# A change to a kernel

A Trainium2 kernel in Tile. Each change is traced through the code before it is run; then its result is given, and at the end why.

## The inputs

From the reference program:

~~~python
D_MODEL = 1024
BATCH = 1
SEQ = 256
DEPTH = 2
CHUNK = 64
Q_BLOCK = 128
EPS = 1e-6
NEG = -1e30
FOX_HEADS = 4
FOX_DIM = 64
DIFF_HEADS = 4
DIFF_QK = 64
DIFF_V = 2 * DIFF_QK
MLA_HEADS = 4
MLA_NOPE = 64
MLA_ROPE = 32
MLA_V = 64
MLA_Q_RANK = 256
MLA_KV_RANK = 128
ROPE_THETA = 10000.0
D_FF = 2816
CONV_W = 3
MIX_WIDTH = FOX_HEADS * FOX_DIM + DIFF_HEADS * DIFF_V + MLA_HEADS * MLA_V
IN_SIZES = (FOX_HEADS * FOX_DIM, FOX_HEADS * FOX_DIM, FOX_HEADS * FOX_DIM, FOX_HEADS,
            DIFF_HEADS * 2 * DIFF_QK, DIFF_HEADS * 2 * DIFF_QK, DIFF_HEADS * DIFF_V,
            MLA_Q_RANK, MLA_KV_RANK, MLA_ROPE)
IN_COLS = sum(IN_SIZES)
RET_HEAD_DIM = 128
RET_WIDTH = D_MODEL // 2
RET_HEADS = RET_WIDTH // RET_HEAD_DIM
HGRN_HEAD_DIM = 128
HGRN_WIDTH = D_MODEL - RET_WIDTH
HGRN_HEADS = HGRN_WIDTH // HGRN_HEAD_DIM
MIX_WIDTH_2 = RET_WIDTH + HGRN_WIDTH
IN_WIDTHS = [RET_WIDTH] * 4 + [HGRN_WIDTH] * 5
IN_COLS_2 = sum(IN_WIDTHS)
RET_CHUNK = 128
HGRN_CHUNK = 64
def setup_inputs(seed=0):
    out = dict(first_inputs(seed))
    for name, value in second_inputs(seed + 1).items():
        if name != "x":
            out[name + "_2"] = value
    return out
def setup_inputs(seed=0):
    import zlib
    import numpy as np
    out = dict(_drawn_inputs(seed))
    spreads = {}
    factors = {'q_norm_g': 8.0,
     'kv_norm_g': 6.026,
     'ret_norm_g_2': 3.542,
     'hgrn_norm_g_2': 3.692,
     'lower_bounds_2': 5.873,
     'norm2_g_2': 2.732,
     'final_norm_g_2': 2.824}
    for name, (base, spread) in spreads.items():
        noise = np.random.default_rng([zlib.crc32(name.encode()), seed]).standard_normal(out[name].shape)
        drawn = base * np.exp(spread * noise) if base else spread * noise
        out[name] = __import__('jax').numpy.asarray(drawn.astype(out[name].dtype))
    for name, factor in factors.items():
        out[name] = (out[name] * factor).astype(out[name].dtype)
    return out
~~~

## The kernel

This version passes the check below. Parts that the changes do not touch are left out, as marked.

~~~python
import math
from contextlib import ExitStack
import numpy as np
import concourse.bass as bass
import concourse.tile as tile
from concourse import mybir
from concourse._compat import with_exitstack
F32 = mybir.dt.float32
F32R = mybir.dt.float32r
U8 = mybir.dt.uint8
AF = mybir.ActivationFunctionType
OP = mybir.AluOpType
AX = mybir.AxisListType
PSUM = bass.MemoryType.PSUM
T = 256
D = 1024
KD = D // 128
DFF = 2816
NEG = -1e30
EPS = 1e-6
BIG = 3.0e38
FENCE = (1, 4)
R_LN1, R_LN2, R_DIFF, R_QN, R_KVN = 0, 16, 32, 34, 38
R_N1, R_N2, R_RET, R_HGRN, R_LB = 40, 56, 72, 80, 88
N_ROWS = 96
def host_constants():
    f = np.float32
    c = {}
    p = np.arange(128)
    t = np.arange(T)
    c["ident"] = np.eye(128, dtype=f)
    c["tri"] = np.stack([(p[:, None] + 128 * m <= t[None, :]) for m in range(2)], 1).astype(f)
    qi = np.concatenate([np.broadcast_to(p[:, None], (128, 128)),
                         np.broadcast_to(128 + p[:, None], (128, 256))], 1)
    ki = np.concatenate([np.broadcast_to(np.arange(128)[None], (128, 128)),
                         np.broadcast_to(t[None], (128, 256))], 1)
    c["fmask"] = np.where(ki <= qi, 0.0, NEG).astype(f)
    cm = (ki // 64) <= (qi // 64)
    c["cmask"] = np.where(cm, 0.0, NEG).astype(f)
    slopes = (2.0 ** (-8.0 * np.arange(1, 5, dtype=f) / 4)).astype(f)
    dist = np.abs(qi - ki).astype(f)
    c["alibi"] = np.stack([np.where(cm, -slopes[h] * dist, f(NEG)) for h in range(4)], 1).astype(f)
    inv = (1.0 / (10000.0 ** (np.arange(16, dtype=f) / 16))).astype(f)
    ang = (t.astype(f)[:, None] * inv[None]).astype(f)
    cos, sin = np.cos(ang).astype(f), np.sin(ang).astype(f)
    rp = np.concatenate([cos, cos, -sin, sin], 1).reshape(2, 128, 64).transpose(1, 0, 2)
    c["rope_a"] = np.stack([rp, rp * f(96.0 ** -0.5)], 1).astype(f)
    inv = (10000.0 ** (-np.arange(64, dtype=np.float64) / 64)).astype(f)
    ang = (t.astype(f)[None, :] * inv[p % 64][:, None]).astype(f).astype(np.float64)
    sgn = np.where(p < 64, -1.0, 1.0)[:, None]
    c["rope_b"] = np.stack([np.cos(ang), np.sin(ang) * sgn], 1).astype(f)
    c["perm"] = (p[:, None] == (p[None, :] + 64) % 128).astype(f)
    lg = np.log1p(-(2.0 ** (-5.0 - np.arange(4))))
    e = np.abs(np.arange(384)[None, :] - 128 - p[:, None])
    c["decay"] = np.stack([np.exp(lg[h] * e) * 128.0 ** -0.5 for h in range(4)], 1).astype(f)
    c["level"] = np.stack([(p[:, None] // (2 * h) == p[None, :] // (2 * h)) & (p[:, None] // h != p[None, :] // h)
                           for h in (1, 2, 4, 8, 16, 32, 64)], 1).astype(f)
    c["iota32"] = np.broadcast_to(np.arange(32, dtype=f), (128, 32))
    return {k: np.ascontiguousarray(v) for k, v in c.items()}
def halves(n=2):
    return [(slice(i * 128, i * 128 + 128)) for i in range(n)]
def interleave(dense, chain):
    active, step, ready = [], 0, None
    chain = list(chain)
    if dense:
        ready = dense[0][0](0)
    while step < len(dense) or active or chain:
        active = [g() for n, g in chain if n == step] + active
        chain = [(n, g) for n, g in chain if n > step]
        active = [g for g in active if next(g, StopIteration) is not StopIteration]
        if step < len(dense):
            now = ready
            if step + 1 < len(dense):
                ready = dense[step + 1][0](step + 1)
            dense[step][1](now)
        step += 1
class Net:
    def __init__(self, ctx, tc, a):
        self.ctx, self.tc, self.nc, self.a = ctx, tc, tc.nc, a
        self.C = self.pool(ctx, "consts")
        self.S = self.pool(ctx, "small", 8)
        self.pa = self.pool(ctx, "pacc", 4, space=PSUM)
        self.pm = self.pool(ctx, "pmm", 4, space=PSUM)
        self.n = 0
    def pool(self, ctx, name, bufs=1, **kw):
        return ctx.enter_context(self.tc.tile_pool(name=name, bufs=bufs, reuse_waits="tile", **kw))
    def nm(self, s):
        self.n += 1
        return f"{s}_{self.n}"
    def til(self, P, shape, tag, bufs=1, dt=F32):
        return P.tile(shape, dt, tag=tag, name=self.nm(tag), bufs=bufs)
    def acc(self):
        return self.pa.tile([128, 512], F32, tag="acc", name=self.nm("acc"))
    def mm(self):
        return self.pm.tile([128, 512], F32, tag="mm", name=self.nm("mm"))
    def small(self, n, tag="sm"):
        return self.S.tile([128, n], F32, tag=f"{tag}{n}", name=self.nm("sm"))
    def col(self, r):
        return self.pc[:, r:r + 1]
    def ring(self, ctx, name, size, **kw):
        self.RAW, self.ring_size, self.ring_next = self.pool(ctx, name, **kw), size, 0
    def raw(self, src, kc, n):
        t = self.RAW.tile([128, kc, n], F32, tag=f"raw{self.ring_next % self.ring_size}", name=self.nm("raw"))
        self.ring_next += 1
        self.nc.sync.dma_start(t, src)
        return t
    def split_w(self, src, kc, n, step=0, P=None):
        raw = self.raw(src, kc, n)
        with ExitStack() as st:
            if FENCE[0] <= step < FENCE[1]:
                for ins in self.fence:
                    st.enter_context(self.tc.issue_after(ins))
            return self.split_parts(raw, kc, n, P)
    def split_parts(self, raw, kc, n, P):
# ... lines 115 to 117 left out
        def part(j):
            if P is not None:
                return self.til(P, [128, u, n], "w", 8, F32R)
            self.w_next += 1
            return self.W.tile([128, u, n], F32R, tag=f"w{self.w_next % self.w_size}", name=self.nm("w" + j))
        for i in range(2):
            h, l = part("h"), part("l")
            r = raw[:, i * u:i * u + u]
            nc.scalar.copy(h, r)
            nc.vector.tensor_sub(l, r, h.bitcast(F32))
            parts.append((h, l))
        return lambda k: (parts[k // u][0][:, k % u], parts[k // u][1][:, k % u])
    def split_x(self, h, l, src, scale=None):
        nc = self.nc
        if scale is None:
            nc.scalar.copy(h, src)
            nc.vector.tensor_sub(l, src, h.bitcast(F32))
        else:
            nc.scalar.activation(h, src, AF.Copy, scale=scale)
            nc.vector.scalar_tensor_tensor(l, src, scale, h.bitcast(F32), OP.mult, OP.subtract)
    def mm_T(self, out, w, ft, x, kc=8):
        nc = self.nc
        for k in range(kc):
            wh, wl = w(k)
            xh, xl = x(k)
            a, b = wh[:, ft * 128:ft * 128 + 128], wl[:, ft * 128:ft * 128 + 128]
            nc.tensor.matmul(out, lhsT=a, rhs=xh, start=k == 0, stop=False)
            nc.tensor.matmul(out, lhsT=a, rhs=xl, start=False, stop=False)
            nc.tensor.matmul(out, lhsT=b, rhs=xh, start=False, stop=k == kc - 1)
    def mm_tok(self, out, x, m, w, c0, n, start, stop):
        nc = self.nc
        (wh, wl), (xh, xl) = w, x
        a, b = xh[:, m * 128:m * 128 + 128], xl[:, m * 128:m * 128 + 128]
        nc.tensor.matmul(out, lhsT=a, rhs=wh[:, c0:c0 + n], start=start, stop=False)
        nc.tensor.matmul(out, lhsT=a, rhs=wl[:, c0:c0 + n], start=False, stop=False)
        nc.tensor.matmul(out, lhsT=b, rhs=wh[:, c0:c0 + n], start=False, stop=stop)
    def item_T(self, w_in, c0, X, done):
        def run(w):
            ps = self.acc()
            for ft in range(2):
                self.mm_T(ps[:, ft * T:ft * T + T], w, ft, X)
            done(ps)
        return [(lambda step: self.split_w(w_in[:, c0:c0 + 256].rearrange("(k p) c -> p k c", p=128), 8, 256, step),
                 run)]
    def items_tok(self, w_in, c0, n, X, done, whole=False):
        acc = []
        def weights(kk, step):
            return self.split_w(w_in[kk * 512:kk * 512 + 512, c0:c0 + n].rearrange("(k p) c -> p k c", p=128), 4, n,
                                step)
        def item(kk):
            def run(w):
                if kk == 0:
                    acc.extend(self.acc() for m in range(2))
                for k in range(4):
                    for m in range(2):
                        self.mm_tok(acc[m][:, :n], X(kk * 4 + k), m, w(k), 0, n, kk + k == 0, kk * 4 + k == 7)
                if kk == 1:
                    done(acc)
            return (lambda step: weights(kk, step), run)
        def run_whole(ws):
            acc.extend(self.acc() for m in range(2))
            for m in range(2):
                for k in range(8):
                    self.mm_tok(acc[m][:, :n], X(k), m, ws[k // 4](k % 4), 0, n, k == 0, k == 7)
            done(acc)
        return [(lambda step: [weights(kk, step) for kk in range(2)], run_whole)] if whole else [item(0), item(1)]
    def rpow(self, ms, k):
        r = self.small(k)
        self.nc.gpsimd.tensor_tensor(r, ms, self.mhalf[:, :k], OP.pow)
        return r
    def token_ms(self, src, junk):
        nc = self.nc
        ss = self.small(2, "ss")
        for n in range(2):
            nc.scalar.activation(junk(n), src[:, n * 512:n * 512 + 512], AF.Square, scale=D ** -0.5,
                                 accum_out=ss[:, n:n + 1])
        ms = self.small(1)
        nc.vector.tensor_scalar(ms, ss[:, 0:1], ss[:, 1:2], None, OP.add)
        return ms
    def token_rstd(self, src, junk):
        ms = self.token_ms(src, junk)
        self.nc.vector.tensor_scalar(ms, ms, EPS, None, OP.add)
        return self.rpow(ms, 1)
    def gain(self, g):
        t = self.G.tile([128, D], F32, tag="g", name=self.nm("gain"), bufs=2)
        self.nc.gpsimd.dma_start(t, bass.AP(tensor=g.tensor, offset=g.offset, ap=[[0, 128], [1, D]]))
        return t
    def norm_T(self, P, g, before=None):
        nc = self.nc
        N = [slice(n * 512, n * 512 + 512) for n in range(2)]
        gb = self.gain(before) if before is not None else None
        g = self.gain(g)
        xs = self.til(P, [128, 2, D], "xs")
        xh = self.til(P, [128, KD, T], "xh", dt=F32R)
        xl = self.til(P, [128, KD, T], "xl", dt=F32R)
        for m in range(2):
            x = self.x[:, m]
            if gb is None:
                r = self.token_rstd(x, lambda n: xs[:, m, N[n]])
                for c in N:
                    nc.vector.scalar_tensor_tensor(xs[:, m, c], x[:, c], r, g[:, c], OP.mult, OP.mult)
            else:
                r1 = self.token_rstd(x, lambda n: self.mm())
                for c in N:
                    nc.vector.tensor_mul(xs[:, m, c], x[:, c], gb[:, c])
                ms = self.token_ms(xs[:, m], lambda n: self.mm())
                nc.vector.tensor_scalar(ms, ms, r1, r1, OP.mult, OP.mult)
                nc.vector.tensor_scalar(ms, ms, EPS, None, OP.add)
                r = self.rpow(ms, 1)
                nc.vector.tensor_mul(r, r, r1)
                for c in N:
                    nc.scalar.activation(x[:, c], xs[:, m, c], AF.Copy, scale=r1)
                    nc.vector.scalar_tensor_tensor(xs[:, m, c], xs[:, m, c], r, g[:, c], OP.mult, OP.mult)
            for kk in range(2):
                ps = self.mm()
                for j in range(4):
                    k = kk * 4 + j
                    nc.tensor.transpose(ps[:, j * 128:j * 128 + 128], xs[:, m, k * 128:k * 128 + 128], self.ident)
                h, l = (z[:, kk * 4:kk * 4 + 4, m * 128:m * 128 + 128] for z in (xh, xl))
                pv = ps.rearrange("p (j t) -> p j t", j=4)
                self.fence = [nc.scalar.copy(h, pv).ins, nc.vector.tensor_sub(l, pv, h.bitcast(F32)).ins]
        return lambda k: (xh[:, k], xl[:, k])
    def setup(self):
        nc, a, C = self.nc, self.a, self.C
        self.x = C.tile([128, 2, D], F32, name="x_res")
        for m in range(2):
            nc.sync.dma_start(self.x[:, m], a["x"][0, m * 128:m * 128 + 128, :])
        self.ident = C.tile([128, 128], F32, name="ident")
        nc.sync.dma_start(self.ident, a["ident"])
        self.mhalf = C.tile([128, 8], F32, name="mhalf")
        nc.vector.memset(self.mhalf, -0.5)
        self.pc = C.tile([128, N_ROWS], F32, name="pcols")
        with ExitStack() as st:
            R = self.pool(st, "rows")
            rows = R.tile([N_ROWS, 128], F32, name="rows")
            for j, (nme, r) in enumerate((("ln1_g", R_LN1), ("ln2_g", R_LN2), ("diff_norm_g", R_DIFF),
                                          ("q_norm_g", R_QN), ("kv_norm_g", R_KVN), ("norm1_g_2", R_N1),
                                          ("norm2_g_2", R_N2), ("ret_norm_g_2", R_RET), ("hgrn_norm_g_2", R_HGRN),
                                          ("lower_bounds_2", R_LB))):
                s = a[nme].rearrange("l (k p) -> (l k) p", p=128)
                (nc.scalar if j % 2 else nc.sync).dma_start(rows[r:r + s.shape[0]], s)
            ps = self.mm()
            nc.tensor.transpose(ps[:, :N_ROWS], rows, self.ident[:N_ROWS, :N_ROWS])
            nc.vector.tensor_copy(self.pc, ps[:, :N_ROWS])
    def const(self, P, name, shape, dt=F32):
        t = P.tile(shape, dt, name=f"c_{name}")
        self.nc.sync.dma_start(t, self.a[name])
        return t
    def setup_a(self, P):
# ... lines 267 to 273 left out
        lam = P.tile([128, 2, 4, 64], F32, name="lam_in")
        for j, nme in enumerate(("lam_q1", "lam_k1", "lam_q2", "lam_k2")):
            s = a[nme]
            q.dma_start(lam[:, :, j, :], bass.AP(tensor=s.tensor, offset=s.offset, ap=[[0, 128], [64, 2], [1, 64]]))
        fb = a["fgate_b"]
        self.fb = P.tile([128, 2, 4], F32, name="fgate_b")
        q.dma_start(self.fb, bass.AP(tensor=fb.tensor, offset=fb.offset, ap=[[0, 128], [4, 2], [1, 4]]))
        pr = P.tile([128, 2, 2, 64], F32, name="lam_pr")
        lv = lam.rearrange("p l (a b) d -> p l a b d", b=2)
        nc.vector.tensor_tensor(pr, lv[:, :, :, 0, :], lv[:, :, :, 1, :], OP.mult)
        sm = P.tile([128, 4], F32, name="lam_s")
        nc.vector.tensor_reduce(sm, pr.rearrange("p l a d -> p (l a) d"), AX.X, OP.add)
        ex = P.tile([128, 4], F32, name="lam_e")
        nc.scalar.activation(ex, sm, AF.Exp)
        exv = ex.rearrange("p (l a) -> p l a", a=2)
        self.lam = P.tile([128, 2], F32, name="lam")
        nc.vector.tensor_sub(self.lam, exv[:, :, 0], exv[:, :, 1])
        self.dg = P.tile([128, 2], F32, name="diff_g")
        for l in range(2):
            li = 0.8 - 0.6 * math.exp(-0.3 * l)
            nc.vector.tensor_scalar(self.lam[:, l:l + 1], self.lam[:, l:l + 1], li, None, OP.add)
            nc.vector.tensor_scalar(self.dg[:, l:l + 1], self.col(R_DIFF + l), 1.0 - li, None, OP.mult)
    def setup_conv(self, P):
        nc, a = self.nc, self.a
        self.cv = P.tile([128, 2, 4, 44], F32, name="conv_cols")
        crow = self.X.tile([44, 2, 4, 128], F32, tag="xs", name="conv_rows")
# ... lines 300 to 304 left out
        ps = self.mm()
        for l in range(2):
            for j in range(4):
                c = (l * 4 + j) * 44
                nc.tensor.transpose(ps[:, c:c + 44], crow[:, l, j, :], self.ident[:44, :44])
        nc.vector.tensor_copy(self.cv.rearrange("p a b c -> p (a b c)"), ps[:, :352])
    def softmax(self, A, ps, bias, tag):
        nc = self.nc
        ns = self.til(A, [128, 384], "ns", 3)
        mx = self.small(2, "mx")
        p = self.til(A, [128, 384], "p" + tag, 4 if tag == "0" else 3)
        rs = self.small(2, "rs")
        for m, (c, n) in enumerate(((0, 128), (128, 256))):
            nc.vector.tensor_tensor_reduce(ns[:, c:c + n], ps[:, c:c + n], bias[:, c:c + n], -1.0, BIG,
                                           OP.add, OP.min, accum_out=mx[:, m:m + 1])
            nc.scalar.activation(p[:, c:c + n], ns[:, c:c + n], AF.Exp, bias=mx[:, m:m + 1], scale=-1.0,
                                 accum_out=rs[:, m:m + 1])
        return p, rs
    def transpose_p(self, A, p):
        nc = self.nc
        ps = self.mm()
        for b in range(3):
            nc.tensor.transpose(ps[:, b * 128:b * 128 + 128], p[:, b * 128:b * 128 + 128], self.ident)
        pt = self.til(A, [128, 384], "pt", 5)
        nc.scalar.copy(pt, ps[:, :384])
        return pt
    def mixer_a(self, i, A, CA):
        nc, a = self.nc, self.a
        w_in = a["w_in"][i]
        X = self.norm_T(self.X, a["ln1_g"][i])
        tile_ = lambda shape, tag, bufs=1, dt=F32: self.til(A, shape, tag, bufs, dt)
        QT = ((0, 128), (128, 256))
        o_pairs = {}
        def pair(k0):
            if k0 not in o_pairs:
                o_pairs[k0] = (self.til(self.X, [128, 2, T], "oh", 3, F32R), self.til(self.X, [128, 2, T], "ol", 3, F32R))
            return o_pairs[k0]
        wq = tile_([128, 2, 384], "wq")
# ... lines 343 to 348 left out
        kT = A.tile([96, 4, T], F32, tag="kT", name=self.nm("kT"))
        qT = A.tile([96, 4, T], F32, tag="qT", name=self.nm("qT"))
        vm, qs = tile_([128, 2, 256], "vm"), tile_([128, 2, 4, 96], "qs")
# ... lines 352 to 409 left out
        dq, dk = tile_([128, 4, T], "dq"), tile_([128, 4, T], "dk")
        def to_sb(dst, scale):
            return lambda ps: nc.scalar.activation(dst.rearrange("p a b -> p (a b)"), ps, AF.Copy, scale=scale)
        def dv_in(acc):
            fin["dv"] = A.tile([128, 2, 512], F32, tag="qT", name=self.nm("dv"))
            for m in range(2):
                nc.scalar.copy(fin["dv"][:, m], acc[m])
        nlf = tile_([128, 2, 4], "nlf")
        def fv_in(acc):
            fin["v"] = tile_([128, 2, 260], "cq")
            for m in range(2):
                nc.vector.tensor_copy(fin["v"][:, m], acc[m][:, :260])
        def fqk_in(name, tag, scale):
            def done(ps):
                dst = fin[name] = tile_([128, 4, T], tag)
                for ft in range(2):
                    for j in range(2):
                        b = slice(64 * j, 64 * j + 64)
                        nc.scalar.activation(dst[b, 2 * ft + j], ps[b, ft * T:ft * T + T], AF.Copy, scale=scale)
            return done
        def gates():
            z, e = tile_([128, 2, 4], "z"), tile_([128, 2, 4], "e")
            nc.vector.tensor_tensor(z, fin["v"][:, :, 256:260], self.fb[:, None, i, :].to_broadcast([128, 2, 4]), OP.add)
            nc.scalar.activation(e, z, AF.Abs)
            nc.scalar.activation(e, e, AF.Exp, scale=-1.0)
            nc.scalar.activation(e, e, AF.Ln, bias=1.0)
            nc.vector.tensor_scalar(z, z, 0.0, None, OP.min)
            nc.vector.tensor_sub(nlf, e, z)
            wc = fin["w"] = self.til(self.X, [128, 2, 4, 128], "xs")
            nc.gpsimd.memset(wc, 0.0)
            for s in range(2):
                for pr in range(2):
                    for j in range(2):
                        base, b = 64 * (1 - j), s * 2 + pr
                        nc.gpsimd.tensor_copy(wc[:, :, b, base + s], nlf[:, :, 2 * pr + j])
                        nc.gpsimd.memset(wc[0:1, 0, b, base + 1 - s:base + 2 - s], -1.0 if s == 0 else 1.0)
            yield
        def forget(pr):
            ps = self.mm()
            for s, dst in ((0, fin["k"]), (1, fin["q"])):
                for m in range(2):
                    nc.tensor.matmul(ps[:, s * T:s * T + T], lhsT=fin["w"][:, m, s * 2 + pr], rhs=self.tri[:, m],
                                     start=m == 0, stop=m == 1)
                for j in range(2):
                    b = slice(64 * (1 - j), 64 * (1 - j) + 64)
                    nc.vector.tensor_copy(dst[b, 2 * pr + j], ps[b, s * T:s * T + T])
            yield from attend(0, pr, lambda h: fin["q"][:, h], lambda h: fin["k"][:, h], self.fmask,
                              lambda m, h: fin["v"][:, m, h * 64:h * 64 + 64])
        def attend(k0, pr, q, k, bias, v):
            hs = (2 * pr, 2 * pr + 1)
            sm = []
            for h in hs:
                ps = self.mm()
                nc.tensor.matmul(ps[:, 0:128], lhsT=q(h)[:, 0:128], rhs=k(h)[:, 0:128], start=True, stop=True)
                nc.tensor.matmul(ps[:, 128:384], lhsT=q(h)[:, 128:256], rhs=k(h), start=True, stop=True)
                sm.append(self.softmax(A, ps, bias, "0"))
            yield
            pts = []
            for p, rs in sm:
                ri = self.small(2)
                nc.vector.reciprocal(ri, rs)
                for m, (c, n) in enumerate(QT):
                    nc.vector.tensor_scalar(p[:, c:c + n], p[:, c:c + n], ri[:, m:m + 1], None, OP.mult)
                pts.append(self.transpose_p(A, p))
            yield
            po = self.mm()
            for kb in range(2):
                for j, h in enumerate(hs):
                    nc.tensor.matmul(po[64 * j:64 * j + 64, kb * 128:T], lhsT=v(kb, h),
                                     rhs=pts[j][:, 2 * kb * 128:2 * kb * 128 + T - kb * 128],
                                     start=kb == 0, stop=kb == 1, tile_position=(0, 64 * j))
            oh, ol = pair(k0)
            self.split_x(oh[:, pr], ol[:, pr], po[:, :T])
        def attend_diff(h):
# ... lines 484 to 489 left out
                P2.append(self.softmax(A, ps, self.alibi[:, h], str(j)))
            yield
            (p1, r1), (p2, r2) = P2
            i1, i2 = self.small(2), self.small(2)
            nc.vector.reciprocal(i1, r1)
            nc.vector.reciprocal(i2, r2)
            nc.vector.tensor_scalar(i2, i2, self.lam[:, i:i + 1], None, OP.mult)
            for m, (c, n) in enumerate(QT):
                nc.vector.tensor_scalar(p2[:, c:c + n], p2[:, c:c + n], i2[:, m:m + 1], None, OP.mult)
                nc.vector.scalar_tensor_tensor(p1[:, c:c + n], p1[:, c:c + n], i1[:, m:m + 1], p2[:, c:c + n],
                                               OP.mult, OP.subtract)
            pt = self.transpose_p(A, p1)
            yield
            while "dv" not in fin:
                yield
            po = self.mm()
            v = lambda m: fin["dv"][:, m, h * 128:h * 128 + 128]
            nc.tensor.matmul(po[:, 0:128], lhsT=pt[:, 0:128], rhs=v(0), start=True, stop=True)
            nc.tensor.matmul(po[:, 128:256], lhsT=pt[:, 128:256], rhs=v(0), start=True, stop=False)
            nc.tensor.matmul(po[:, 128:256], lhsT=pt[:, 256:384], rhs=v(1), start=False, stop=True)
            ss = self.small(2, "ss")
            od = tile_([128, 2, 128], "od", 2)
            for m in range(2):
                nc.scalar.activation(od[:, m], po[:, m * 128:m * 128 + 128], AF.Square, scale=128.0 ** -0.5,
                                     accum_out=ss[:, m:m + 1])
            nc.vector.tensor_copy(od.rearrange("p a b -> p (a b)"), po[:, :T])
            ms = self.small(2)
            nc.vector.tensor_scalar(ms, ss, EPS, None, OP.add)
            r = self.rpow(ms, 2)
            yield
            for m in range(2):
                nc.vector.tensor_scalar(od[:, m], od[:, m], r[:, m:m + 1], None, OP.mult)
            ps = self.mm()
            for m in range(2):
                nc.tensor.transpose(ps[:, m * 128:m * 128 + 128], od[:, m], self.ident)
            oh, ol = pair(2 + h // 2 * 2)
            self.split_x(oh[:, h % 2], ol[:, h % 2], ps[:, :T], self.dg[:, i:i + 1])
        mla = lambda pr: attend(6, pr, lambda h: qT[:, h], lambda h: kT[:, h], self.cmask,
                                lambda m, h: vm[:, m, h * 64:h * 64 + 64])
        dense = self.items_tok(w_in, 2308, 416, X, latent_in, True) + self.items_tok(w_in, 512, 260, X, fv_in)
        dense += self.item_T(w_in, 0, X, fqk_in("q", "fq", 0.125)) + self.item_T(w_in, 256, X, fqk_in("k", "wq", 1.0))
        for half in range(2):
            hs = slice(2 * half, 2 * half + 2)
            dense += self.item_T(w_in, 772 + 256 * half, X, to_sb(dq[:, hs], 0.125))
            dense += self.item_T(w_in, 1284 + 256 * half, X, to_sb(dk[:, hs], 1.0))
        dense += self.items_tok(w_in, 1796, 512, X, dv_in)
        dense += self.items_out(a["w_o"][i], pair, (6, 0, 2, 4))
        interleave(dense, [(1, latent), (3, gates)] + [(4 + pr, lambda pr=pr: mla(pr)) for pr in range(2)] +
                   [(5 + pr, lambda pr=pr: forget(pr)) for pr in range(2)] +
                   [(7 + h, lambda h=h: attend_diff(h)) for h in range(4)] +
                   ([(7, lambda: self.setup_conv(CA))] if i == 0 else []))
    def items_out(self, w, pair, order):
        acc = []
        def weights(k0):
            return self.split_w(w[k0 * 128:k0 * 128 + 256, :].rearrange("(k p) c -> p k c", p=128), 2, D)
        def item(j):
            last = j == len(order) - 2
            ks = order[j:] if last else order[j:j + 1]
            def run(ws):
                if j == 0:
                    acc.extend([self.acc() for n in range(2)] for m in range(2))
                self.tok_block(acc, [(pair(k0), w_) for k0, w_ in zip(ks, ws)], j == 0, last)
            return (lambda step: [weights(k0) for k0 in ks], run)
        return [item(j) for j in range(len(order) - 1)]
    def tok_block(self, acc, blocks, first, last):
# ... lines 555 to 568 left out
    def rope_a_apply(self, A, dst, src, which, m, nh):
        nc = self.nc
        tab = self.rope_a[:, which, m]
        bc = lambda c0, n: tab[:, None, c0:c0 + n].to_broadcast([128, nh, n])
        t = self.til(A, [128, nh, 32], f"rope{nh}", 2)
        nc.vector.tensor_tensor(t[:, :, 0:16], src[:, :, 16:32], bc(32, 16), OP.mult)
        nc.vector.tensor_tensor(t[:, :, 16:32], src[:, :, 0:16], bc(48, 16), OP.mult)
        nc.vector.tensor_tensor(dst, src, bc(0, 32), OP.mult)
        nc.vector.tensor_add(dst, dst, t)
    def ff_a(self, i, A):
        nc, a = self.nc, self.a
        w_up, w_down = a["w_up"][i], a["w_down"][i]
        X = self.norm_T(self.X, a["ln2_g"][i])
        acc = [[self.acc() for n in range(2)] for m in range(2)]
        NB, LAG = DFF // 256, 3
        def up(b):
            ps, y = [], []
            for s in range(2):
# ... lines 587 to 592 left out
                for j in range(2):
                    ft = s * 22 + b * 2 + j
                    cw = lambda r: self.cv[:, i, r, ft:ft + 1]
                    pj, yj = ps[s][:, j * T:j * T + T], y[s][:, j]
                    nc.scalar.activation(yj, pj, AF.Identity, bias=cw(3), scale=cw(2))
                    for d in (1, 2):
                        nc.vector.scalar_tensor_tensor(yj[:, d:], pj[:, :T - d], cw(2 - d), yj[:, d:],
                                                       OP.mult, OP.add)
            hh = self.til(A, [128, 2, T], "hh", LAG + 1, F32R)
            hl = self.til(A, [128, 2, T], "hl", LAG + 1, F32R)
# ... lines 603 to 606 left out
        def weights(b, P=None):
            return self.split_w(w_down[b * 256:b * 256 + 256, :].rearrange("(k p) c -> p k c", p=128), 2, D, P=P)
        H = {}
# ... lines 610 to 616 left out
    def final_norm(self, P, g):
        nc = self.nc
        t = self.til(P, [128, 2, D], "xs")
        nc.gpsimd.dma_start(t[:, 0], bass.AP(tensor=g.tensor, offset=g.offset, ap=[[0, 128], [1, D]]))
        for m in range(2):
            r = self.token_rstd(self.x[:, m], lambda n: t[:, 1, n * 512:n * 512 + 512])
            for n in range(2):
                c = slice(n * 512, n * 512 + 512)
                nc.vector.scalar_tensor_tensor(self.x[:, m, c], self.x[:, m, c], r, t[:, 0, c], OP.mult, OP.mult)
    def setup_b(self, P):
# ... lines 627 to 631 left out
        self.wr = P.tile([128, 2, KD, 16], F32, name="w_router")
        for l in range(2):
            nc.sync.dma_start(self.wr[:, l], self.a["w_router_2"][l].rearrange("(k p) e -> p k e", p=128))
        self.level = P.tile([128, 7, 128], U8, name="level")
        with ExitStack() as s:
            Q = self.pool(s, "level_rows")
# ... lines 638 to 641 left out
        e = P.tile([128, 2, 4], F32, name="lb_e")
# ... lines 643 to 650 left out
        self.lb = P.tile([128, 4], F32, name="lb")
        nc.vector.tensor_add(self.lb, e[:, 0], e[:, 1])
        nc.vector.tensor_sub(self.lb, self.lb, e[:, 0])
        self.omlb = P.tile([128, 4], F32, name="omlb")
        nc.vector.tensor_scalar(self.omlb, self.lb, -1.0, 1.0, OP.mult, OP.add)
    def mixer_b(self, i, A):
        nc, a = self.nc, self.a
        w_in = a["w_in_2"][i]
        X = self.norm_T(self.X, a["norm1_g_2"][i], a["final_g"] if i == 0 else None)
        tile_ = lambda shape, tag, bufs=1, dt=F32: self.til(A, shape, tag, bufs, dt)
        cs = 128.0 ** -0.5
        TS = halves()
        o_pairs = {}
        def pair(k0):
            if k0 not in o_pairs:
                o_pairs[k0] = (self.til(self.X, [128, 2, T], "oh", 3, F32R), self.til(self.X, [128, 2, T], "ol", 3, F32R))
            return o_pairs[k0]
        ZQ, ZK = tile_([128, 2, 4, T], "ZQ"), tile_([128, 2, 4, T], "ZK")
        F = [[tile_([128, 4, T], f"F0{d}") for d in range(2)]]
        q2, ks = tile_([128, 4, T], "q2"), tile_([128, 4, T], "ks")
        AT = tile_([128, 2, 4, T], "AT")
# ... lines 672 to 674 left out
            def done(ps):
                pv = ps.rearrange("p (h t) -> p h t", h=2)
                nc.scalar.activation(F[0][d][:, hs], pv, AF.Sigmoid)
                nc.scalar.activation(ZK[:, 1 - d, hs], pv, AF.Sigmoid, scale=-1.0)
                if i > 0:
                    for h in (2 * half, 2 * half + 1):
                        nc.vector.tensor_scalar(F[0][d][:, h], F[0][d][:, h], self.omlb[:, h:h + 1],
                                                self.lb[:, h:h + 1], OP.mult, OP.add)
                        nc.vector.tensor_scalar(ZK[:, 1 - d, h], ZK[:, 1 - d, h], self.omlb[:, h:h + 1], None,
                                                OP.mult)
            return done
        def q_in(half):
            hs = slice(2 * half, 2 * half + 2)
            def done(ps):
                sg = tile_([128, 512], "sg", 2)
                nc.scalar.activation(sg, ps, AF.Sigmoid)
                nc.gpsimd.tensor_tensor(ks[:, hs], ZK[:, 0, hs], ZK[:, 1, hs], OP.add)
                nc.vector.scalar_tensor_tensor(q2[:, hs].rearrange("p a b -> p (a b)"), ps, cs, sg, OP.mult, OP.mult)
                for d in range(2):
                    nc.vector.tensor_tensor(ZQ[:, d, hs], F[0][d][:, hs], q2[:, hs], OP.mult)
            return done
        def zview(z, off, n, step):
            zz = z.rearrange("p d h t -> p (d h t)")[:, off:off + 1]
            return bass.AP(tensor=zz.tensor, offset=zz.offset,
                           ap=[list(zz.ap[0]), [step + 4 * T, 2], [2 * step, n // (2 * step)], [1, step]])
        def recurrence():
# ... lines 701 to 706 left out
            for j in range(7):
                h_ = 1 << j
                iv = lambda v: v.rearrange("p (n two r) -> p two n r", two=2, r=h_)
                KC = tile_([128, 4, T], "KC", 2)
# ... lines 711 to 728 left out
                if j < 6:
                    f = tile_([128, 2, 4, T >> j + 1], f"F{2 - (j + 1) % 2}")
                    F.append([f[:, d] for d in range(2)])
                    if j == 0:
                        for d in range(2):
                            nc.vector.tensor_tensor(f[:, d].rearrange("p h n -> p (h n)"), Fv[d][:, :, 0],
                                                    Fv[d][:, :, 1], OP.mult)
                    else:
                        fv = fw.rearrange("p d h (n two) -> p d (h n) two", two=2)
                        nc.vector.tensor_tensor(f.rearrange("p d h n -> p d (h n)"), fv[:, :, :, 0], fv[:, :, :, 1],
# ... lines 739 to 741 left out
            for m in range(2):
                ps = self.mm()
                for h in range(4):
                    nc.tensor.matmul(ps[:, h * 128:h * 128 + 128], lhsT=ZK[:, m, h, TS[m]],
                                     rhs=ZQ[:, 1 - m, h, TS[1 - m]], start=True, stop=True)
                nc.scalar.copy(AT[:, m, :, TS[1 - m]], ps.rearrange("p (h t) -> p h t", h=4))
        def recurrence_out():
            o.append(self.til(self.X, [128, 2, 512], "xs"))
            for m in range(2):
                ph = self.mm()
# ... lines 752 to 755 left out
                ss = self.small(1, "ss")
                nc.scalar.activation(o[0][:, m], ph, AF.Square, scale=512.0 ** -0.5, accum_out=ss)
                ms = self.small(1)
                nc.vector.tensor_scalar(ms, ss, EPS, None, OP.add)
                r = self.rpow(ms, 1)
                nc.scalar.activation(o[0][:, m], ph, AF.Copy, scale=r)
            yield
        def recurrence_gate():
            for m in range(2):
                nc.vector.tensor_mul(o[0][:, m], o[0][:, m], val["hg"][:, m])
            yield
            for pr in range(2):
                ps = self.mm()
                oh, ol = pair(4 + 2 * pr)
                for j in range(2):
                    for m in range(2):
                        nc.tensor.transpose(ps[:, j * T + m * 128:j * T + m * 128 + 128],
                                            o[0][:, m, (2 * pr + j) * 128:(2 * pr + j) * 128 + 128], self.ident)
                    self.split_x(oh[:, j], ol[:, j], ps[:, j * T:j * T + T], self.col(R_HGRN + 4 * i + 2 * pr + j))
        val = {}
        def rope_in(name, half):
            def done(ps):
                if half == 0:
                    val[name] = self.til(self.X, [128, 4, T], "xs") if name == "rq" else tile_([128, 4, T], "F01")
                dst = val[name][:, 2 * half:2 * half + 2]
                raw = tile_([128, 512], "sg", 2)
                nc.scalar.copy(raw, ps)
                sw = self.mm()
                nc.tensor.matmul(sw, lhsT=self.perm, rhs=raw, start=True, stop=True)
# ... lines 785 to 790 left out
        def copy_in(name, tag):
            def done(acc):
                dst = val[name] = tile_([128, 2, 512], tag)
                for m in range(2):
                    nc.scalar.copy(dst[:, m], acc[m])
            return done
        def silu_in(name, tag):
            def done(acc):
                dst = val[name] = tile_([128, 2, 512], tag)
                for m in range(2):
                    nc.scalar.activation(dst[:, m], acc[m], AF.Sigmoid)
                    nc.vector.tensor_mul(dst[:, m], dst[:, m], acc[m])
            return done
        def retention(h):
            ps = self.mm()
            for s in range(2):
                nc.tensor.matmul(ps[:, s * T:s * T + T], lhsT=val["rk"][:, h, TS[s]], rhs=val["rq"][:, h], start=True, stop=True)
            ra = tile_([128, 2, T], "tmp", 2)
            for s in range(2):
                nc.vector.tensor_tensor(ra[:, s], ps[:, s * T:s * T + T],
                                        self.decay[:, h, 128 - 128 * s:384 - 128 * s], OP.mult)
            yield
            po = self.mm()
            for m in range(2):
                for s in range(2):
                    nc.tensor.matmul(po[:, m * 128:m * 128 + 128], lhsT=ra[:, s, TS[m]],
                                     rhs=val["rv"][:, s, h * 128:h * 128 + 128], start=s == 0, stop=s == 1)
            ss = self.small(2, "ss")
            od = tile_([128, 2, 128], "od", 2)
            for m in range(2):
                nc.scalar.activation(od[:, m], po[:, m * 128:m * 128 + 128], AF.Square, scale=128.0 ** -0.5,
                                     accum_out=ss[:, m:m + 1])
            ms = self.small(2)
            nc.vector.tensor_scalar(ms, ss, EPS, None, OP.add)
            r = self.rpow(ms, 2)
            for m in range(2):
                nc.vector.scalar_tensor_tensor(od[:, m], po[:, m * 128:m * 128 + 128], r[:, m:m + 1],
                                               val["rg"][:, m, h * 128:h * 128 + 128], OP.mult, OP.mult)
            yield
            ps = self.mm()
            for m in range(2):
                nc.tensor.transpose(ps[:, TS[m]], od[:, m], self.ident)
            oh, ol = pair(h // 2 * 2)
            self.split_x(oh[:, h % 2], ol[:, h % 2], ps[:, :T], self.col(R_RET + 4 * i + h))
        dense = self.items_tok(w_in, 1024, 512, X, copy_in("rv", "rv"), True)
        for d, c0 in ((1, 2560), (0, 3072)):
            for half in range(2):
                dense += self.item_T(w_in, c0 + 256 * half, X, f_in(d, half))
        for half in range(2):
            dense += self.item_T(w_in, 2048 + 256 * half, X, q_in(half))
        for c0, name in ((0, "rq"), (512, "rk")):
            for half in range(2):
                dense += self.item_T(w_in, c0 + 256 * half, X, rope_in(name, half))
        dense += self.items_tok(w_in, 1536, 512, X, silu_in("rg", "F00"))
        dense += self.items_tok(w_in, 3584, 512, X, copy_in("hv", "ks"))
        dense += self.items_tok(w_in, 4096, 512, X, silu_in("hg", "q2"))
        dense += self.items_out(a["w_out_2"][i], pair, (0, 2, 4, 6))
        interleave(dense, [(7, recurrence)] + [(12 + h, lambda h=h: retention(h)) for h in range(4)] +
                   [(16, recurrence_out), (17, recurrence_gate)])
    def experts(self, i, A):
        nc, a = self.nc, self.a
        tile_ = lambda shape, tag, bufs=1, dt=F32: self.til(A, shape, tag, bufs, dt)
        gc = lambda k: self.col(R_N2 + i * 8 + k)
        TS = halves()
        wr = self.wr[:, i]
        xs = self.til(self.X, [128, 2, D], "xs")
        for m in range(2):
            r = self.token_rstd(self.x[:, m], lambda n: xs[:, m, n * 512:n * 512 + 512])
            for n in range(2):
                c = slice(n * 512, n * 512 + 512)
                nc.vector.tensor_scalar(xs[:, m, c], self.x[:, m, c], r, None, OP.mult)
        xT = self.til(self.X, [128, KD, T], "xe")
        for kk in range(KD // 2):
            ps = self.mm()
            for m in range(2):
                for j in range(2):
                    k = kk * 2 + j
                    nc.tensor.transpose(ps[:, j * T + m * 128:j * T + m * 128 + 128], xs[:, m, k * 128:k * 128 + 128],
                                        self.ident)
            nc.scalar.activation(xT[:, 2 * kk], ps[:, :T], AF.Copy, scale=gc(2 * kk))
            nc.vector.tensor_scalar(xT[:, 2 * kk + 1], ps[:, T:], gc(2 * kk + 1), None, OP.mult)
        lp = self.mm()
        for k in range(KD):
            nc.tensor.matmul(lp[0:16, :T], lhsT=wr[:, k], rhs=xT[:, k], start=k == 0, stop=k == KD - 1)
        lT = A.tile([16, T], F32, tag="wk", name=self.nm("lT"))
        nc.vector.tensor_copy(lT, lp[0:16, :T])
        lp = self.mm()
        for m in range(2):
            nc.tensor.transpose(lp[:, m * 16:m * 16 + 16], lT[:, TS[m]], self.ident[:16, :16])
        lv = lp[:, :32].rearrange("p (m e) -> p m e", m=2)
        nmx = self.small(2, "mx")
        nc.vector.tensor_reduce(nmx, lv, AX.X, OP.max, negate=True)
# ... lines 883 to 889 left out
        ps = self.mm()
        for m in range(2):
            nc.tensor.transpose(ps[0:16, TS[m]], af[:, m], self.ident)
        e16 = lambda tag, n=T: A.tile([16, n], F32, tag=tag, name=self.nm(tag))
        wk, top, sel, cum = e16("wk"), e16("top", 8), e16("sel"), e16("cum")
# ... lines 895 to 898 left out
        nc.vector.tensor_scalar(sel, wk, 0.0, None, OP.is_lt)
        nc.vector.tensor_tensor_scan(cum, sel, sel, 0.0, OP.add, OP.max)
        nc.vector.tensor_mul(cum, cum, sel)
        ps = self.mm()
        for m in range(2):
            nc.tensor.transpose(ps[:, m * 16:m * 16 + 16], cum[:, TS[m]], self.ident[:16, :16])
        pos = tile_([128, 2, 16], "pos")
        nc.vector.tensor_scalar(pos.rearrange("p m e -> p (m e)"), ps[:, :32], -1.0, None, OP.add)
        oh = self.til(self.X, [128, 2, 16, 32], "onehot", dt=F32R)
        for m in range(2):
            nc.vector.tensor_tensor(oh[:, m], self.iota32[:, None, :].to_broadcast([128, 16, 32]),
                                    pos[:, m, :, None].to_broadcast([128, 16, 32]), OP.is_equal)
        xsh = self.til(self.X, [128, 2, D], "xh", dt=F32R)
        xsl = self.til(self.X, [128, 2, D], "xl", dt=F32R)
        for m in range(2):
# ... lines 914 to 938 left out
        def product(w, rows, lhs, acc, first, last):
            tl = [self.raw(w[e0:e0 + 2, rows, :].rearrange("e p f -> p e f"), 2, 1024) for e0 in (4 * g, 4 * g + 2)]
            for n in range(2):
                for e in range(4):
                    nc.tensor.matmul(acc[n][32 * e:32 * e + 32], lhsT=lhs(e),
                                     rhs=tl[e // 2][:, e % 2, n * 512:n * 512 + 512], start=first, stop=last,
                                     tile_position=(0, 32 * e))
        for g in range(4):
            G = [self.acc() for n in range(2)]
            U = [self.acc() for n in range(2)]
# ... lines 949 to 964 left out
            Y = [self.mm() for n in range(2)]
# ... lines 966 to 976 left out
    def weight_pools(self, ctx, name):
        self.G = self.pool(ctx, f"gains_{name}", side="right")
        self.ring(ctx, f"raw_{name}", 3, side="right")
        self.W, self.w_size, self.w_next = self.pool(ctx, f"split_{name}", side="right"), 12, 0
    def run(self, out):
        nc = self.nc
        self.setup()
        with ExitStack() as sw:
            self.weight_pools(sw, "a")
            with ExitStack() as s:
                CA = self.pool(s, "consts_a")
                for i in range(2):
                    with ExitStack() as s2:
                        A = self.pool(s2, f"mix_a{i}")
                        self.X = self.pool(s2, f"mix_ax{i}")
                        self.mixer_a(i, A, CA)
                    with ExitStack() as s2:
                        A = self.pool(s2, f"ff_a{i}")
# ... lines 995 to 997 left out
            CB = self.pool(s, "consts_b")
# ... lines 999 to 1009 left out
    def run_mixer_b(self, i):
        with ExitStack() as s:
            A = self.pool(s, f"mix_b{i}")
            self.X = self.pool(s, f"mix_bx{i}")
            self.mixer_b(i, A)
    def run_experts(self, i):
        with ExitStack() as s:
            self.ring(s, f"raw_e{i}", 15)
            A = self.pool(s, f"exp_{i}")
            self.X = self.pool(s, f"exp_x{i}", side="right")
            self.experts(i, A)
@with_exitstack
def tile_kernel(ctx: ExitStack, tc: tile.TileContext, a, out):
    Net(ctx, tc, a).run(out)
_INS = ['x', 'ln1_g', 'w_in', 'fgate_b', 'lam_q1', 'lam_k1', 'lam_q2', 'lam_k2', 'diff_norm_g', 'q_norm_g', 'w_uq',
# ... lines 1025 to 1027 left out
_OUT = ((1, 256, 1024), 'float32')
def kernel(**inputs):
# ... lines 1030 to 1035 left out
    for name, v in given.items():
        key = f"in_{name}_dram"
        arrays[key] = v
        args[name] = nc.dram_tensor(key, v.shape, mybir.dt.from_np(v.dtype), kind="ExternalInput").ap()
    out = nc.dram_tensor("out_0_dram", _OUT[0], mybir.dt.from_np(np.dtype(_OUT[1])), kind="ExternalOutput").ap()
# ... lines 1041 to 1045 left out
~~~

## The check

Each version is built for the chip and then run in the instruction-level simulator with its race detector on. The run must end, and the outputs must be finite and agree with the reference within bounds. A version can fail by a data race, a semaphore race, a deadlock, NaN or inf, wrong values, a read of memory that it has not written, or a refusal by the build. The simulator fills memory that was never written with NaN and refuses most reads of bytes that still belong to an earlier tile. Tile gives a tile its slot at its first write; tiles of one tag take their slots in the order in which the code first writes them, while other ready work may be reordered; a deadlock over slots is found when the kernel is built.

## Change 1, to the kernel above

~~~diff
--- before.py
+++ after.py
@@ -20,6 +20,7 @@
 EPS = 1e-6
 BIG = 3.0e38
 FENCE = (1, 4)
+PRI = 100
 R_LN1, R_LN2, R_DIFF, R_QN, R_KVN = 0, 16, 32, 34, 38
 R_N1, R_N2, R_RET, R_HGRN, R_LB = 40, 56, 72, 80, 88
 N_ROWS = 96
@@ -65,7 +66,7 @@
     if dense:
         ready = dense[0][0](0)
     while step < len(dense) or active or chain:
-        active = [g() for n, g in chain if n == step] + active
+        active = active + [g() for n, g in chain if n == step]
         chain = [(n, g) for n, g in chain if n > step]
         active = [g for g in active if next(g, StopIteration) is not StopIteration]
         if step < len(dense):
@@ -211,31 +212,32 @@
         xh = self.til(P, [128, KD, T], "xh", dt=F32R)
         xl = self.til(P, [128, KD, T], "xl", dt=F32R)
         for m in range(2):
-            x = self.x[:, m]
-            if gb is None:
-                r = self.token_rstd(x, lambda n: xs[:, m, N[n]])
-                for c in N:
-                    nc.vector.scalar_tensor_tensor(xs[:, m, c], x[:, c], r, g[:, c], OP.mult, OP.mult)
-            else:
-                r1 = self.token_rstd(x, lambda n: self.mm())
-                for c in N:
-                    nc.vector.tensor_mul(xs[:, m, c], x[:, c], gb[:, c])
-                ms = self.token_ms(xs[:, m], lambda n: self.mm())
-                nc.vector.tensor_scalar(ms, ms, r1, r1, OP.mult, OP.mult)
-                nc.vector.tensor_scalar(ms, ms, EPS, None, OP.add)
-                r = self.rpow(ms, 1)
-                nc.vector.tensor_mul(r, r, r1)
-                for c in N:
-                    nc.scalar.activation(x[:, c], xs[:, m, c], AF.Copy, scale=r1)
-                    nc.vector.scalar_tensor_tensor(xs[:, m, c], xs[:, m, c], r, g[:, c], OP.mult, OP.mult)
-            for kk in range(2):
-                ps = self.mm()
-                for j in range(4):
-                    k = kk * 4 + j
-                    nc.tensor.transpose(ps[:, j * 128:j * 128 + 128], xs[:, m, k * 128:k * 128 + 128], self.ident)
-                h, l = (z[:, kk * 4:kk * 4 + 4, m * 128:m * 128 + 128] for z in (xh, xl))
-                pv = ps.rearrange("p (j t) -> p j t", j=4)
-                self.fence = [nc.scalar.copy(h, pv).ins, nc.vector.tensor_sub(l, pv, h.bitcast(F32)).ins]
+            with self.tc.high_priority(offset=PRI):
+                x = self.x[:, m]
+                if gb is None:
+                    r = self.token_rstd(x, lambda n: xs[:, m, N[n]])
+                    for c in N:
+                        nc.vector.scalar_tensor_tensor(xs[:, m, c], x[:, c], r, g[:, c], OP.mult, OP.mult)
+                else:
+                    r1 = self.token_rstd(x, lambda n: self.mm())
+                    for c in N:
+                        nc.vector.tensor_mul(xs[:, m, c], x[:, c], gb[:, c])
+                    ms = self.token_ms(xs[:, m], lambda n: self.mm())
+                    nc.vector.tensor_scalar(ms, ms, r1, r1, OP.mult, OP.mult)
+                    nc.vector.tensor_scalar(ms, ms, EPS, None, OP.add)
+                    r = self.rpow(ms, 1)
+                    nc.vector.tensor_mul(r, r, r1)
+                    for c in N:
+                        nc.scalar.activation(x[:, c], xs[:, m, c], AF.Copy, scale=r1)
+                        nc.vector.scalar_tensor_tensor(xs[:, m, c], xs[:, m, c], r, g[:, c], OP.mult, OP.mult)
+                for kk in range(2):
+                    ps = self.mm()
+                    for j in range(4):
+                        k = kk * 4 + j
+                        nc.tensor.transpose(ps[:, j * 128:j * 128 + 128], xs[:, m, k * 128:k * 128 + 128], self.ident)
+                    h, l = (z[:, kk * 4:kk * 4 + 4, m * 128:m * 128 + 128] for z in (xh, xl))
+                    pv = ps.rearrange("p (j t) -> p j t", j=4)
+                    self.fence = [nc.scalar.copy(h, pv).ins, nc.vector.tensor_sub(l, pv, h.bitcast(F32)).ins]
         return lambda k: (xh[:, k], xl[:, k])
     def setup(self):
         nc, a, C = self.nc, self.a, self.C
~~~

### Trace

1. The hunks, in order.
- `PRI = 100` adds a number. It touches no memory.
- `interleave`: `[new] + active` becomes `active + [new]`. Within one step, running generators now advance before those that start. This permutes first writes over tags that generators share: `mm` (4 PSUM banks), `sm2`/`ss2` (8 each), `od` (2), `oh`/`ol` (3).
- `norm_T`: the body of `for m in range(2)` goes under `high_priority(offset=PRI)`. Shapes, tags and instructions stay the same.

2. `norm_T`. Does the indentation change a value? `x` is bound inside the loop, and `self.fence` is still assigned on each `kk`, so its final value is the pair from m=1, kk=1, as before. The tiles `xs`, `xh` and `xl` are made outside the block. Priority permutes ready work only; dependencies still come from the accesses. The lines show no new edge and no new operand.

3. Step numbers in `mixer_a`. Dense items: 0 is latent (whole), 1 and 2 are fv, 3 is fq, 4 is fk, 5 to 8 are dq/dk twice, 9 and 10 are dv, 11 to 13 are output. Generators advance before `dense[step][1](now)`, so `fin["dv"]` first exists for generators at step 11.

4. Does an early consumer lose its producer? `gates` starts at 3, after `fv_in` at 2. `forget(0)` starts at 5, after fq (3), fk (4) and `gates` (3). Parts of `latent` are left out. Its parts now precede those of a generator starting in the same step, so `mla`, which reads `qT`, `kT` and `vm`, cannot come to precede a `latent` part that it used to follow. Closed for values.

5. `p0` and `pt` in the early steps. At step 5 the old order wrote `mla1` and `forget0` softmaxes before `mla0` transposed its p tiles, so six p0 tiles were open in code order against four slots. The new order runs `mla0` stage 2 first: 2 open, 0, then 2, then 4. For `pt`, at step 6 `mla0` consumes its two before four more are written. Both are easier than before.

6. Pairs. `pair(6)` opens at 6, `pair(0)` at 7. `pair(2)` and `pair(4)` open at 12, now in that order. The fourth pair needs the slot of `pair(6)`, read by output item 0 at step 11. No loop there.

7. `attend_diff` timing. Lines 484 to 489 are left out; the printed yields give stage 1 at 7+h and stage 2 at 8+h, then `while "dv" not in fin: yield`.
- h=0: 7, 8, waits at 9 and 10, stage 3 at 11, stage 4 at 12.
- h=1: 8, 9, waits at 10, stage 3 at 11, stage 4 at 12.
- h=2: 9, 10, stage 3 at 11, stage 4 at 12.
- h=3: 10, stage 2 at 11, stage 3 at 12, stage 4 at 13.

So step 11 opens three `od` tiles against `od = tile_([128, 2, 128], "od", 2)`, each held until the stage 4 transpose.

8. Does a third `od` tile alone stop the kernel? No: the old order had three as well. Old step 11 ran h3 stage 2, then h2, h1, h0 stage 3. The third tile, od(h0), waited for h2 stage 4. That needs r(h2), already written, and an `mm` tile that follows T3, po2, po1, po0 and po3 in first-write order. T3 (the h3 transpose) needed reciprocals that came first in `sm2`, and po3 needs only pt3, `dv` and a bank. po2 is released once od(h2) is filled, giving its bank to the transpose. The loop stayed open.

9. New step 11: h0, h1, h2 stage 3, then h3 stage 2. First writes per tag:
- `od`: od0, od1, od2.
- `sm2`: ms0, r0, ms1, r1, ms2, r2, i1(h3), i2(h3).
- `mm`: po0, po1, po2, T3, then at step 12 ps0 of h0 stage 4.

Follow od2. Its first write is `nc.scalar.activation(od[:, m], po[...], AF.Square, ..., accum_out=ss[:, m:m + 1])`. It needs the slot of od0 or od1.

10. What frees od0? Its last reader is `nc.tensor.transpose(ps[:, m * 128:m * 128 + 128], od[:, m], self.ident)` in h0 stage 4, whose target ps0 is an `mm` tile. First writes in a tag keep code order, so ps0 follows T3. The other candidate, od1, is freed by ps1, which is later still.

11. What does T3 need? `transpose_p(A, p1)` reads p1 after `scalar_tensor_tensor(p1..., i1[:, m:m + 1], p2...)`, so it needs i1(h3) and i2(h3). Both are `self.small(2)`, tag `sm2`, and their first writes follow ms2 and r2. ms2 is `tensor_scalar(ms, ss, EPS, ...)` and needs ss2, which the activation that first writes od2 produces.

12. The ring is therefore: od2 → release of od0 → ps0 → T3 → i1(h3) → ms2 → ss of h2 → od2. Could the reordering of ready work break it? Each link is a data dependency, a slot release or the first-write order within a tag, so none of the instructions is ready. Could more free slots help? `sm2` has 8 and `mm` has 4 banks, but the links through them rest on order rather than count. Only `od` is short, with 2 slots for 3 tiles. High priority in `norm_T` touches none of these.

13. `mixer_b`, briefly. Retention h runs at 12+h, 13+h and 14+h, so `od` is opened at 13+h and closed at 14+h; old-first order closes it before the next opens. `recurrence_out` takes `xs` at 16, after the last read of `rq` at 15. `pair(6)` opens at 18, after output item 0 at 17 read `pair(0)`. No fault in the printed lines; `recurrence` is partly left out.

14. Weighing. Values keep their producers, and `norm_T` is only reprioritised. The one fault found is the closed ring at step 11 of the first `mixer_a`, present on every schedule that keeps first-write order within tags. It is met while slots are assigned, before any simulation. The remaining doubt is the unseen head of `attend_diff`, where a further yield would shift the steps. The forecast is a deadlock over slots, found at build.

Verdict before the run: it deadlocks (chance of passing: 12 in 100).

### Result

The version deadlocked.

~~~text
DeadlockException: Deadlock detected!
Tile gain_862_4840 (needed by I-4841, InstDMACopy from kernel.py::204) is waiting for a slot of tag 'g' of pool 'gains_a' (bufs=2); all of that tag's slots are held by gain_308_1518, gain_557_3479.
Tile od_269_1308 (needed by I-1309, InstActivation from kernel.py::515) is waiting for a slot of tag 'od' of pool 'mix_a0' (bufs=2); all of that tag's slots are held by od_259_1282, od_264_1295.
Tile raw_358_1851 (needed by I-1852, InstDMACopy from kernel.py::106) is waiting for a slot of tag 'raw2' of pool 'raw_a' (bufs=1); all of that tag's slots are held by raw_333_1641.
Tile wh_334_1643 (needed by I-1645, InstTensorCopy from kernel.py::127) is waiting for a slot of tag 'w9' of pool 'split_a' (bufs=1); all of that tag's slots are held by wh_298_1409.
Tile wh_336_1647 (needed by I-1649, InstTensorCopy from kernel.py::127) is waiting for a slot of tag 'w11' of pool 'split_a' (bufs=1); all of that tag's slots are held by wh_300_1413.
Tile raw_365_1917 (needed by I-1918, InstDMACopy from kernel.py::106) is waiting for a slot of tag 'raw0' of pool 'raw_a' (bufs=1); all of that tag's slots are held by raw_342_1713.
Tile raw_374_1989 (needed by I-1990, InstDMACopy from kernel.py::106) is waiting for a slot of tag 'raw1' of pool 'raw_a' (bufs=1); all of that tag's slots are held by raw_349_1779.
If the tiles on a line above must be live at the same time, raise bufs= for their tag or give some of them another tag.
  line 1043, in kernel: with tile.TileContext(nc, schedule_with_timeline_sim=True) as tc:
~~~

## Trying a fix

Steps 9 to 12 found it: od_269 is od2, waiting at line 515 while od_259 (od0) and od_264 (od1) hold both slots. The gain, raw and w lines are likely downstream. Three od tiles need three slots; tag ns has three, idle after step 10.

~~~diff
--- before.py
+++ after.py
@@ -511,5 +511,5 @@
             nc.tensor.matmul(po[:, 128:256], lhsT=pt[:, 256:384], rhs=v(1), start=False, stop=True)
             ss = self.small(2, "ss")
-            od = tile_([128, 2, 128], "od", 2)
+            od = tile_([128, 2, 128], "ns", 3)
             for m in range(2):
                 nc.scalar.activation(od[:, m], po[:, m * 128:m * 128 + 128], AF.Square, scale=128.0 ** -0.5,
~~~

At step 11 od0, od1 and od2 each get an ns slot, so r2, the h3 reciprocals, T3 and then ps0 can proceed. od3 comes at step 12 after ps0 frees od0. The last softmax starts at step 10, so ns is not needed again in that mixer. A 1 KiB tile fits the 1.5 KiB slot and the od allocation disappears from mix_a. Left-out lines and a later hidden ring remain the risks. Chance of passing: 85 in 100.

The patched version passed the check.

The run confirms that three slots open the ring and that the raw, w and gain waits were downstream; it ran in the simulator, not on a chip. That `ns` is idle after step 10 rests partly on the left-out head of `attend_diff`. The patch cures the fault for the check; `od` tiles now also wait for `ns` slots of earlier softmaxes. Three slots under tag `od` would be another way, if space allows.

## Why change 1 failed

The rule that decides the case is stated with the check: tiles of one tag are first written in code order, however ready work is reordered. With it, a free `mm` bank or `sm2` slot cannot help a tile that comes later in its tag. The old order was protected because head 3's reciprocals and transpose came before the stage 3 tiles.

On a chip. The build stops while the instructions are being ordered, so no program exists and nothing reaches a chip.

The trace in hindsight. Steps 9 to 12 decided it and hold. Recounted, `mixer_a` has 14 dense items, `dv` is filled at item 10, and heads 0 to 2 reach stage 3 at step 11. Step 7 rested on printed yields with the head of `attend_diff` left out; the three consecutive `od` names in the message bear it out. The message lists no `mm` or `sm2` wait, so the links through them stay a derivation from the code. The first build never settled step 13's clearance of `mixer_b`; the patched version keeps two `od` slots there and passed.

To carry over. When a change reorders how generators advance within a step, write out the first writes of every shared tag for the fullest step. For each tile beyond the slot count, follow what frees the earlier slot through the first-write order of the other tags.
